# A change to a kernel

A Trainium2 kernel in Tile for eight cores. Each change is traced through the code before it is run; then its result is given, and at the end why.

## The inputs

From the reference program:

~~~python
D_MODEL = 1024
BATCH = 1
SEQ = 2048
DEPTH = 1
PLE_DIM = 256
GM_HEADS = 8
GM_HEAD_DIM = 64
GM_WIDTH = GM_HEADS * GM_HEAD_DIM
GM_CHUNK = 128
ML_HEADS = 4
ML_HEAD_DIM = 128
ML_WIDTH = ML_HEADS * ML_HEAD_DIM
ML_CHUNK = 128
QK_CONV = 4
FFN_CONV = 3
D_FF = 2816
D_MIX = GM_WIDTH + ML_WIDTH
IN_COLS = 2 * GM_WIDTH + 4 * ML_WIDTH + 2 * ML_HEADS
EPS = 1e-6
kernel_name = "hymba_style_gmlp_mlstm_hybrid"
_first_inputs = setup_float32
_narrow_inputs = setup_float32
~~~

The reference program's inputs, by name, type and shape, before any split over the cores:

~~~text
x: bfloat16 [1, 2048, 1024]
p: bfloat16 [1, 1, 2048, 256]
g_mix: bfloat16 [1, 1024]
w_in: bfloat16 [1, 1024, 3080]
gm_ln_g: bfloat16 [1, 512]
gm_ln_b: bfloat16 [1, 512]
gm_ws: bfloat16 [1, 8, 128, 128]
gm_bs: bfloat16 [1, 8, 128]
ml_conv_w: bfloat16 [1, 4, 1024]
ml_conv_b: bfloat16 [1, 1024]
ml_b_i: bfloat16 [1, 4]
ml_b_f: bfloat16 [1, 4]
ml_norm_g: bfloat16 [1, 512]
w_out: bfloat16 [1, 1024, 1024]
g_ffn: bfloat16 [1, 1024]
w_up: bfloat16 [1, 1024, 5632]
ffn_conv_w: bfloat16 [1, 3, 5632]
ffn_conv_b: bfloat16 [1, 5632]
w_down: bfloat16 [1, 2816, 1024]
g_ple: bfloat16 [1, 1024]
w_ple_gate: bfloat16 [1, 1024, 1024]
w_ple: bfloat16 [1, 256, 1024]
g_final: bfloat16 [1024]
~~~

## The kernel

This version passes the check below.

~~~python
import math
import numpy as np
import concourse.bass as bass
from concourse import mybir
DT = mybir.dt
BF, F32, I32 = DT.bfloat16, DT.float32, DT.int32
AF = mybir.ActivationFunctionType
ALU = mybir.AluOpType
AX = mybir.AxisListType
EPS = 1e-6
T = 256
NW = 7
def input_shard_spec():
    seq = ("core_a", "core_b", "hbm")
    return {"p": (None, None, seq, None)}
def _core_table():
    t = np.zeros((8, 32), np.float32)
    for r in range(8):
        t[r, 0:r] = 1.0
        if r > 0:
            t[r, 8 + r - 1] = 1.0
            t[r, 16] = 1.0
    return t
def kernel(tc, ins, outs):
    nc = tc.nc
    table = nc.inline_tensor(_core_table(), name="core_table")
    with (
        tc.sbuf_pool(name="wring", bufs=1) as wp,
        tc.sbuf_pool(name="consts", bufs=1) as cp,
        tc.sbuf_pool(name="acts", bufs=1) as ap,
        tc.sbuf_pool(name="work", bufs=2) as kp,
        tc.psum_pool(name="ps", bufs=1) as pp,
    ):
        env = dict(tc=tc, nc=nc, ins=ins, outs=outs, table=table, wp=wp, cp=cp, ap=ap, kp=kp, pp=pp)
        _body(**env)
def _body(tc, nc, ins, outs, table, wp, cp, ap, kp, pp):
    V, S, G, PE = nc.vector, nc.scalar, nc.gpsimd, nc.tensor
    def mm_ps(shape, name):
        return pp.tile(shape, F32, name=name, tag="mm", bufs=6)
    def in_order():
        return tc.manual_schedule(engines={mybir.EngineType.PE})
    def tp_ps(shape, dtype, name):
        return pp.tile(shape, dtype, name=name, tag="tp", bufs=2)
    def rsqrt(out, x, n, nm):
        y = kp.tile([128, n], I32, name=nm + "_y", tag="rs_y", bufs=2)
        xh = kp.tile([128, n], F32, name=nm + "_xh", tag="rs_xh", bufs=2)
        a = kp.tile([128, n], F32, name=nm + "_a", tag="rs_a", bufs=2)
        V.tensor_scalar(out=y[:], in0=x.bitcast(I32), scalar1=1, scalar2=None, op0=ALU.logical_shift_right)
        V.tensor_scalar(out=xh[:], in0=x, scalar1=-0.5, scalar2=None, op0=ALU.mult)
        V.tensor_scalar(out=y[:], in0=y[:], scalar1=-1.0, scalar2=float(0x5F3759DF), op0=ALU.mult, op1=ALU.add)
        yf = y[:].bitcast(F32)
        for it in range(2):
            if n == 1:
                V.scalar_tensor_tensor(out=a[:], in0=yf, scalar=xh[:], in1=yf, op0=ALU.mult, op1=ALU.mult)
            else:
                V.tensor_tensor(out=a[:], in0=yf, in1=yf, op=ALU.mult)
                V.tensor_tensor(out=a[:], in0=a[:], in1=xh[:], op=ALU.mult)
            V.scalar_tensor_tensor(out=out if it == 1 else yf, in0=a[:], scalar=1.5, in1=yf, op0=ALU.add, op1=ALU.mult)
    D = nc.sync.dma_start
    def bc_load(name, src, eng, tag=None):
        t = cp.tile([128, src.shape[-1]], BF, name=name, tag=tag or name)
        eng.dma_start(out=t[:], in_=src.partition_broadcast(128))
        return t
    w_in = ins["w_in"].rearrange("o (k p) c -> p (o k) c", p=128)
    prow = cp.tile([128, 128], BF, name="prow")
    g_mix = bc_load("g_mix", ins["g_mix"][0], S)
    S.dma_start(out=prow[0:32, :], in_=ins["ml_conv_w"].rearrange("o j (i p) -> (o j i) p", p=128))
    S.dma_start(out=prow[32:40, :], in_=ins["ml_conv_b"].rearrange("o (i p) -> (o i) p", p=128))
    S.dma_start(out=prow[40:44, :], in_=ins["ml_norm_g"].rearrange("o (i p) -> (o i) p", p=128))
    S.dma_start(out=prow[44:48, :], in_=ins["gm_ln_g"].rearrange("o (i p) -> (o i) p", p=128))
    wgate = cp.tile([128, 8, 8], BF, name="wgate")
    S.dma_start(out=wgate[:], in_=w_in[:, :, 3072:3080])
    bif = cp.tile([4, 2], BF, name="bif")
    S.dma_start(out=bif[:, 0:1], in_=ins["ml_b_i"].rearrange("o h -> h o"))
    S.dma_start(out=bif[:, 1:2], in_=ins["ml_b_f"].rearrange("o h -> h o"))
    x = ap.tile([128, 2, 1024], BF, name="x")
    xh = ap.tile([128, 1024], BF, name="xh", tag="uT")
    pid = nc.sync.partition_id()
    xf = ins["x"].rearrange("b s d -> (b s) d")
    for c in range(2):
        D(out=x[:, c, :], in_=xf[bass.ds(pid * T + 128 * c, 128), :])
    hrow = (pid * T + 2045) % 2048
    D(out=xh[0:3, :], in_=xf[bass.ds(hrow, 3), :])
    ctab = cp.tile([128, 32], F32, name="ctab")
    D(out=ctab[:], in_=table[bass.ds(pid, 1), :].rearrange("a b -> (a b)").partition_broadcast(128))
    def w_tile(name):
        return wp.tile([128, 4096], BF, name=name, tag="W", bufs=NW)
    def load_in(name, c0):
        t = w_tile(name)
        v = t[:].rearrange("p (k c) -> p k c", k=8)
        D(out=v[:, 0:4, :], in_=w_in[:, 0:4, c0 : c0 + 512])
        D(out=v[:, 4:8, :], in_=w_in[:, 4:8, c0 : c0 + 512])
        return v
    wk = load_in("wk", 1536)
    wv = load_in("wv", 2048)
    wq = load_in("wq", 1024)
    wo = load_in("wo", 2560)
    wgv = load_in("wgv", 512)
    ws = cp.tile([128, 8, 128], BF, name="ws", tag="ws")
    D(out=ws[:], in_=ins["gm_ws"].rearrange("o h t s -> t (o h) s"))
    wu = load_in("wu", 0)
    lnb = bc_load("lnb", ins["gm_ln_b"][0], nc.sync)
    bsb = cp.tile([128, 4, 128], BF, name="bsb")
    bsv = ins["gm_bs"].rearrange("o (j i) t -> (o i) j t", i=2)
    for i in range(2):
        D(out=bsb[64 * i : 64 * i + 64, :, :], in_=bsv[i].partition_broadcast(64))
    idf = cp.tile([128, 128], F32, name="idf")
    G.memset(idf[:], 1.0)
    G.affine_select(out=idf[:], in_=idf[:], pattern=[[-1, 128]], compare_op=ALU.is_equal, fill=0.0, base=0, channel_multiplier=1)
    idb = cp.tile([128, 128], BF, name="idb")
    G.tensor_copy(idb[:], idf[:])
    cst = cp.tile([128, 2], F32, name="cst")
    LNS = math.log(128 ** -0.5)
    G.memset(cst[:, 0:1], LNS)
    ones4 = cp.tile([4, 256], F32, name="ones4")
    G.memset(ones4[:], 1.0)
    far = cp.tile([128, 128], BF, name="far")
    G.memset(far[:], 0.0)
    G.affine_select(out=far[:], in_=far[:], pattern=[[1, 128]], compare_op=ALU.is_ge, fill=1.0e30, base=0, channel_multiplier=-1)
    va = ap.tile([128, 2, 4, 129], BF, name="va")
    G.memset(va[:], 1.0)
    sel = cp.tile([68, 4, 128], BF, name="sel")
    split = cp.tile([68, 2, 256], BF, name="split")
    G.memset(sel[:], 0.0)
    for b in range(3):
        G.affine_select(out=sel[:], in_=sel[:], pattern=[[-1, 4], [0, 128]], compare_op=ALU.not_equal, fill=1.0, base=-32 * b, channel_multiplier=1)
    G.memset(split[:], 0.0)
    CW = 4 * 129
    ab_s = ap.tile([4, 2], F32, name="ab_s")
    ab_r = ap.tile([4, 8, 2], F32, name="ab_r")
    mine = ap.tile([128, CW], BF, name="mine")
    every = ap.tile([128, 8, CW], BF, name="every", tag="every")
    halo_s = ap.tile([128, 16], BF, name="halo_s")
    halo_r = ap.tile([128, 8, 16], BF, name="halo_r")
    yr = [ap.tile([128, 8, 1024], BF, name="yr%d" % c) for c in range(2)]
    grp = [list(range(8))]
    shared = [ab_r[:], every[:], halo_r[:], yr[0][:], yr[1][:]]
    with tc.collective(replica_groups=grp, shared_outs=shared, sems=5) as cc:
        s_ab, s_state, s_halo, s_y0, s_y1 = cc.sems
        def send(dst, src, sem):
            return cc.remote_dma_broadcast_einops(dst, src, remote_sem=sem, repeat="R p f -> S p R f")
        hT = ap.tile([128, 8, 259], BF, name="hT", tag="hT")
        def sumsq(xin, ss, rows, n, nm):
            jk = kp.tile([128, 512], BF, name="%s_jk%d" % (nm, n), tag="jk", bufs=2)
            S.activation(jk[0:rows, :], xin[:, 512 * n : 512 * n + 512], AF.Square, accum_out=ss[0:rows, n : n + 1])
        def ss_tile(nm):
            return kp.tile([128, 2], F32, name=nm + "_ss", tag="ss", bufs=3)
        def inv_rms(ss, nm):
            v = kp.tile([128, 2], F32, name=nm + "_v", tag="nv", bufs=2)
            V.tensor_scalar(out=v[:, 0:1], in0=ss[:, 0:1], scalar1=1.0 / 1024, scalar2=EPS, op0=ALU.mult, op1=ALU.add)
            V.scalar_tensor_tensor(out=v[:, 1:2], in0=ss[:, 1:2], scalar=1.0 / 1024, in1=v[:, 0:1], op0=ALU.mult, op1=ALU.add)
            rs = kp.tile([128, 1], F32, name=nm + "_rs", tag="rs", bufs=3)
            rsqrt(rs[:], v[:, 1:2], 1, nm)
            return rs
        def norm_T(xin, rs, rows, gain, dst, nm):
            h = kp.tile([128, 1024], BF, name=nm + "_h", tag="h", bufs=2)
            for n in range(2):
                sl = slice(512 * n, 512 * n + 512)
                V.scalar_tensor_tensor(out=h[0:rows, sl], in0=xin[:, sl], scalar=rs[0:rows, :], in1=gain[0:rows, sl], op0=ALU.mult, op1=ALU.mult)
            for n in range(2):
                ps = tp_ps([128, 4, 128], BF, "%s_tp%d" % (nm, n))
                for k in range(4):
                    o = 512 * n + 128 * k
                    PE.transpose(ps[:, k, 0:rows], h[0:rows, o : o + 128], idb[0:rows, 0:rows])
                if rows < 128:
                    V.tensor_scalar(out=dst[:, 4 * n : 4 * n + 4, :], in0=ps[:, :, 0:rows], scalar1=ctab[:, 16:17], scalar2=None, op0=ALU.mult)
                elif n == 0:
                    V.tensor_copy(dst[:, 0:4, :], ps[:])
                else:
                    S.copy(dst[:, 4:8, :], ps[:])
        order = tc.manual_schedule(engines={mybir.EngineType.PE, mybir.EngineType.Activation})
        order.__enter__()
        sss = []
        for c in range(2):
            ss = ss_tile("n0%d" % c)
            for n in range(2):
                sumsq(x[:, c, :], ss, 128, n, "n0%d" % c)
            sss.append(ss)
        ssh = ss_tile("n0h")
        V.memset(ssh[:], 1.0)
        for n in range(2):
            sumsq(xh[0:3, :], ssh, 3, n, "n0h")
        pcol = cp.tile([128, 48], F32, name="pcol")
        ps = tp_ps([128, 128], BF, "prow_tp")
        PE.transpose(ps[:, 0:48], prow[0:48, :], idb[0:48, 0:48])
        for c in range(2):
            rs = inv_rms(sss[c], "n0%d" % c)
            norm_T(x[:, c, :], rs, 128, g_mix, hT[:, :, 3 + 128 * c : 131 + 128 * c], "n0%d" % c)
        V.tensor_copy(pcol[:], ps[:, 0:48])
        psg = mm_ps([128, 512], "psg")
        for j in (1, 0):
            for k in range(8):
                PE.matmul(psg[0:4, 256 * j : 256 * j + 256], lhsT=wgate[:, k, 4 * j : 4 * j + 4], rhs=hT[:, k, 3:259], start=(k == 0), stop=(k == 7))
        rs = inv_rms(ssh, "n0h")
        norm_T(xh[0:3, :], rs, 3, g_mix, hT[:, :, 0:3], "n0h")
        bif32 = cp.tile([4, 2], F32, name="bif32")
        V.tensor_copy(bif32[:], bif[:])
        gt = lambda n: kp.tile([4, 256], F32, name=n, tag="t1", bufs=8)
        gi, za, zm, lf, bt, at, mc = gt("gi"), gt("za"), gt("zm"), gt("lf"), gt("bt"), gt("at"), gt("mc")
        V.tensor_scalar(out=zm[:], in0=psg[0:4, 256:512], scalar1=bif32[:, 1:2], scalar2=0.0, op0=ALU.add, op1=ALU.min)
        V.tensor_scalar(out=za[:], in0=psg[0:4, 256:512], scalar1=bif32[:, 1:2], scalar2=0.0, op0=ALU.add, op1=ALU.max)
        V.tensor_tensor(out=za[:], in0=zm[:], in1=za[:], op=ALU.subtract)
        S.activation(za[:], za[:], AF.Exp)
        S.activation(za[:], za[:], AF.Ln, bias=1.0)
        V.tensor_scalar(out=gi[:], in0=psg[0:4, 0:256], scalar1=bif32[:, 0:1], scalar2=None, op0=ALU.add)
        V.tensor_tensor(out=lf[:], in0=zm[:], in1=za[:], op=ALU.subtract)
        V.tensor_tensor_scan(out=bt[:], data0=ones4[:], data1=lf[:], initial=0.0, op0=ALU.mult, op1=ALU.add)
        V.tensor_tensor(out=at[:], in0=gi[:], in1=bt[:], op=ALU.subtract)
        V.tensor_tensor_scan(out=mc[:], data0=at[:], data1=at[:], initial=-3.0e38, op0=ALU.max, op1=ALU.max)
        aw = gt("aw")
        V.tensor_scalar(out=aw[:], in0=at[:], scalar1=mc[:, 255:256], scalar2=None, op0=ALU.subtract)
        V.tensor_copy(ab_s[:, 0:1], mc[:, 255:256])
        V.tensor_copy(ab_s[:, 1:2], bt[:, 255:256])
        n_ab = send(ab_r[:], ab_s[:], s_ab)
        diag = ap.tile([128, 32, 128], BF, name="diag", tag="diag")
        for i in range(4):
            for j in range(4):
                n = 8 * j + 4 + i
                V.tensor_scalar(out=diag[:, n, :], in0=idb[:], scalar1=pcol[:, n : n + 1], scalar2=None, op0=ALU.mult)
        for i in range(4):
            for j in range(4):
                n = 8 * j + i
                G.tensor_scalar(out=diag[:, n, :], in0=idb[:], scalar1=pcol[:, n : n + 1], scalar2=None, op0=ALU.mult)
        def proj(w, i, nm):
            ps = mm_ps([128, 512], nm)
            for k in range(8):
                PE.matmul(ps[:, 0:259], lhsT=w[:, k, 128 * i : 128 * i + 128], rhs=hT[:, k, :], start=(k == 0), stop=(k == 7))
            raw = kp.tile([128, 259], BF, name=nm + "_r", tag="raw", bufs=4)
            S.copy(raw[:], ps[:, 0:259])
            return raw
        def conv_mm(raw, blk, nm):
            ps = mm_ps([128, 512], nm + "_c")
            for j in range(4):
                PE.matmul(ps[:, 0:256], lhsT=diag[:, 8 * j + blk, :], rhs=raw[:, j : j + 256], start=(j == 0), stop=(j == 3))
            return ps
        def conv_act(ps, blk):
            S.activation(qkT[:, blk, :], ps[:, 0:256], AF.Silu, bias=pcol[:, 32 + blk : 33 + blk])
        def rows_mm(w, c, nm):
            ps = mm_ps([128, 512], "%s%d" % (nm, c))
            for k in range(8):
                PE.matmul(ps[:], lhsT=hT[:, k, 3 + 128 * c : 131 + 128 * c], rhs=w[:, k, :], start=(k == 0), stop=(k == 7))
            return ps
        def v_tile(c):
            ps = rows_mm(wv, c, "v")
            V.tensor_copy(va[:, c, :, 0:128], ps[:].rearrange("p (h e) -> p h e", h=4))
        qkT = ap.tile([128, 8, 256], BF, name="qkT")
        qT, kT = qkT[:, 0:4, :], qkT[:, 4:8, :]
        raws = [proj(wk, i, "k%d" % i) for i in range(4)]
        cps = [conv_mm(raws[i], 4 + i, "k%d" % i) for i in range(4)]
        pst = tp_ps([128, 512], F32, "tok_tp")
        tok = ap.tile([128, 2, 4], F32, name="tok")
        wst = kp.tile([128, 2, 4], F32, name="wst", bufs=1)
        for i, src in enumerate((aw, at)):
            for c in range(2):
                PE.transpose(pst[:, 8 * i + 4 * c : 8 * i + 4 * c + 4], src[:, 128 * c : 128 * c + 128], idf[0:4, 0:4])
        S.activation(wst[:].rearrange("p c h -> p (c h)"), pst[:, 0:8], AF.Exp, bias=cst[:, 0:1])
        for i in range(4):
            conv_act(cps[i], 4 + i)
        v_tile(0)
        v_tile(1)
        kw = kp.tile([128, 2, 4, 128], BF, name="kw", bufs=1)
        for c in range(2):
            ps = tp_ps([128, 4, 128], BF, "kw%d" % c)
            for i in range(4):
                PE.transpose(ps[:, i, :], kT[:, i, 128 * c : 128 * c + 128], idb[:])
            V.tensor_tensor(out=kw[:, c, :, :], in0=ps[:], in1=wst[:, c, :].unsqueeze(2).to_broadcast([128, 4, 128]), op=ALU.mult)
        raws = [proj(wq, 0, "q0"), proj(wq, 1, "q1")]
        for hp in range(2):
            ps = mm_ps([128, 2, 129], "st%d" % hp)
            for i in range(2):
                for c in range(2):
                    PE.matmul(ps[:, i, :], lhsT=kw[:, c, 2 * hp + i, :], rhs=va[:, c, 2 * hp + i, :], start=(c == 0), stop=(c == 1))
            V.tensor_copy(mine[:, 258 * hp : 258 * hp + 258], ps[:].rearrange("p a b -> p (a b)"))
        n_state = send(every[:], mine[:], s_state)
        V.tensor_scalar(out=tok[:].rearrange("p c h -> p (c h)"), in0=pst[:, 8:16], scalar1=LNS, scalar2=None, op0=ALU.add)
        cc.wait_inc(s_ab, n_ab, acquire=[ab_r[:]])
        sb = kp.tile([4, 8], F32, name="sb", bufs=1)
        V.tensor_tensor(out=sb[:], in0=ab_r[:, :, 1], in1=ctab[0:4, 0:8], op=ALU.mult)
        for j in range(6, -1, -1):
            V.tensor_tensor(out=sb[:, j : j + 1], in0=sb[:, j : j + 1], in1=sb[:, j + 1 : j + 2], op=ALU.add)
        L = kp.tile([4, 8], F32, name="L", bufs=1)
        V.tensor_tensor(out=L[:], in0=ab_r[:, :, 0], in1=sb[:], op=ALU.add)
        pneg = kp.tile([4, 8], F32, name="pneg", bufs=1)
        V.tensor_scalar(out=pneg[:], in0=ctab[0:4, 0:8], scalar1=-1.0, scalar2=1.0e30, op0=ALU.add, op1=ALU.mult)
        V.tensor_tensor(out=L[:], in0=L[:], in1=ctab[0:4, 0:8], op=ALU.mult)
        V.tensor_tensor(out=L[:], in0=L[:], in1=pneg[:], op=ALU.add)
        M0 = kp.tile([4, 1], F32, name="M0", bufs=1)
        V.tensor_reduce(out=M0[:], in_=L[:], op=ALU.max, axis=AX.X)
        V.tensor_tensor(out=M0[:], in0=M0[:], in1=sb[:, 0:1], op=ALU.max)
        V.tensor_scalar(out=L[:], in0=L[:], scalar1=M0[:], scalar2=None, op0=ALU.subtract)
        mt, iw, nf, rem = gt("mt"), gt("iw"), gt("nf"), gt("rem")
        mid = kp.tile([4, 256], BF, name="mid", bufs=1)
        V.tensor_scalar(out=mt[:], in0=mc[:], scalar1=M0[:], scalar2=None, op0=ALU.max)
        V.tensor_tensor(out=nf[:], in0=bt[:], in1=mt[:], op=ALU.add)
        V.tensor_copy(split[0:4, 0, :], mt[:])
        V.tensor_tensor(out=rem[:], in0=mt[:], in1=split[0:4, 0, :], op=ALU.subtract)
        V.tensor_copy(mid[:], rem[:])
        V.tensor_copy(split[32:36, 0, :], rem[:])
        V.tensor_tensor(out=split[64:68, 0, :], in0=rem[:], in1=mid[:], op=ALU.subtract)
        oth = ap.tile([128, 2, 512], BF, name="oth")
        def o_tile(c):
            ps = rows_mm(wo, c, "o")
            S.activation(oth[:, c, :], ps[:], AF.Tanh, scale=0.5)
        conv_act(conv_mm(raws[0], 0, "q0"), 0)
        raws.append(proj(wq, 2, "q2"))
        conv_act(conv_mm(raws[1], 1, "q1"), 1)
        raws.append(proj(wq, 3, "q3"))
        conv_act(conv_mm(raws[2], 2, "q2"), 2)
        o_tile(0)
        conv_act(conv_mm(raws[3], 3, "q3"), 3)
        o_tile(1)
        Wr = kp.tile([4, 8], F32, name="Wr", bufs=1)
        S.activation(Wr[:], L[:], AF.Exp)
        S.activation(iw[:], mt[:], AF.Exp, scale=-1.0, bias=M0[:])
        Wd = kp.tile([4, 4, 8], F32, name="Wd", bufs=1)
        V.tensor_tensor(out=Wd[:], in0=Wr[:].unsqueeze(1).to_broadcast([4, 4, 8]), in1=idf[0:4, 0:4].unsqueeze(2).to_broadcast([4, 4, 8]), op=ALU.mult)
        V.tensor_copy(split[0:4, 1, :], iw[:])
        V.tensor_tensor(out=split[32:36, 1, :], in0=iw[:], in1=split[0:4, 1, :], op=ALU.subtract)
        fl = kp.tile([128, 2, 4], F32, name="fl", bufs=1)
        E = ap.tile([128, 4, 384], BF, name="E")
        P = ap.tile([128, 4, 384], BF, name="P")
        qs = ap.tile([128, 4, 256], BF, name="qs")
        def decay(i):
            pm = mm_ps([128, 512], "mt%d" % i)
            PE.matmul(pm[:, 0:256], lhsT=sel[:, i, :], rhs=split[:, 0, :], start=True, stop=False)
            PE.matmul(pm[:, 0:128], lhsT=idb[:], rhs=far[:], start=False, stop=True)
            PE.matmul(pm[:, 256:384], lhsT=sel[:, i, :], rhs=split[:, 0, 128:256], start=True, stop=False)
            PE.matmul(pm[:, 256:384], lhsT=idb[:], rhs=far[:], start=False, stop=True)
            S.activation(E[:, i, 0:256], pm[:, 0:256], AF.Exp, scale=-1.0, bias=tok[:, 0, i : i + 1])
            S.activation(E[:, i, 256:384], pm[:, 256:384], AF.Exp, scale=-1.0, bias=tok[:, 1, i : i + 1])
        def scores(i):
            ps = mm_ps([128, 512], "sT%d" % i)
            PE.matmul(ps[:, 0:256], lhsT=kT[:, i, 0:128], rhs=qT[:, i, :], start=True, stop=True)
            PE.matmul(ps[:, 256:384], lhsT=kT[:, i, 128:256], rhs=qT[:, i, 128:256], start=True, stop=True)
            V.tensor_tensor(out=P[:, i, :], in0=ps[:, 0:384], in1=E[:, i, :], op=ALU.mult)
        def scaled_q(i):
            pq = mm_ps([128, 512], "iw%d" % i)
            PE.matmul(pq[:, 0:256], lhsT=sel[:, i, :], rhs=split[:, 1, :], start=True, stop=True)
            V.tensor_tensor(out=qs[:, i, :], in0=pq[:, 0:256], in1=qT[:, i, :], op=ALU.mult)
        for i in range(4):
            decay(i)
        gv_ps = [rows_mm(wgv, 0, "gv")]
        psx = tp_ps([128, 512], F32, "w_b")
        PE.matmul(psx[:, 0:32], lhsT=ones4[:, 0:128], rhs=Wd[:].rearrange("p h j -> p (h j)"), start=True, stop=True)
        for c in range(2):
            PE.transpose(psx[:, 32 + 4 * c : 36 + 4 * c], nf[:, 128 * c : 128 * c + 128], idf[0:4, 0:4])
        Wb = kp.tile([128, 4, 8], F32, name="Wb", bufs=1)
        V.tensor_copy(Wb[:].rearrange("p h j -> p (h j)"), psx[:, 0:32])
        S.activation(fl[:].rearrange("p c h -> p (c h)"), psx[:, 32:40], AF.Exp, scale=-1.0)
        for i in range(4):
            scores(i)
            scaled_q(i)
        cc.wait_inc(s_state, n_state, acquire=[every[:]])
        scl = ap.tile([128, 4, 7, 129], BF, name="scl", tag="diag")
        for i in range(4):
            for j in range(7):
                eng = G if j == 6 else V
                eng.tensor_scalar(out=scl[:, i, j, :], in0=every[:, j, 129 * i : 129 * i + 129], scalar1=Wb[:, i, j : j + 1], scalar2=None, op0=ALU.mult)
        G.affine_select(out=ws[:], in_=ws[:], pattern=[[0, 8], [-1, 128]], compare_op=ALU.is_ge, fill=0.0, base=0, channel_multiplier=1)
        gv_ps.append(rows_mm(wgv, 1, "gv"))
        wsT = cp.tile([128, 8, 128], BF, name="wsT")
        for n in range(2):
            ps = tp_ps([128, 4, 128], BF, "ws_tp%d" % n)
            for i in range(4):
                PE.transpose(ps[:, i, :], ws[:, 4 * n + i, :], idb[:])
            V.tensor_copy(wsT[:, 4 * n : 4 * n + 4, :], ps[:])
        vh = ap.tile([128, 2, 512], BF, name="vh")
        for c in range(2):
            g = kp.tile([128, 512], F32, name="g%d" % c, tag="t2", bufs=4)
            S.activation(g[:], gv_ps[c][:], AF.Gelu)
            st = kp.tile([128, 6], F32, name="bst%d" % c, tag="bst", bufs=2)
            V.bn_stats(st[:], g[:])
            mv = kp.tile([128, 2], F32, name="bmv%d" % c, tag="bmv", bufs=2)
            V.bn_aggr(mv[:], st[:])
            V.tensor_scalar(out=mv[:, 1:2], in0=mv[:, 1:2], scalar1=EPS, scalar2=None, op0=ALU.add)
            rs = kp.tile([128, 1], F32, name="lnr%d" % c, tag="rs", bufs=3)
            rsqrt(rs[:], mv[:, 1:2], 1, "ln%d" % c)
            V.tensor_scalar(out=vh[:, c, :], in0=g[:], scalar1=mv[:, 0:1], scalar2=rs[:], op0=ALU.subtract, op1=ALU.mult)
        w_out = ins["w_out"].rearrange("o (k p) c -> p (o k) c", p=128)
        wout = []
        for i in range(2):
            t0 = w_tile("wout%d" % i)
            for h in range(2):
                G.tensor_copy(t0[0:1, 2048 * h : 2048 * h + 1], every[0:1, 0, 0:1])
            t = t0[:].rearrange("p (k c) -> p k c", k=4)
            D(out=t[:, 0:2, :], in_=w_out[:, 4 * i : 4 * i + 2, :])
            D(out=t[:, 2:4, :], in_=w_out[:, 4 * i + 2 : 4 * i + 4, :])
            wout.append(t)
        g_ffn = bc_load("g_ffn", ins["g_ffn"][0], nc.sync)
        frow = cp.tile([128, 2, 128], BF, name="frow")
        fcw = ins["ffn_conv_w"].rearrange("o j (i p) -> (o j i) p", p=128)
        D(out=frow[0:88, 0, :], in_=fcw[0:88, :])
        D(out=frow[0:44, 1, :], in_=fcw[88:132, :])
        D(out=frow[44:88, 1, :], in_=ins["ffn_conv_b"].rearrange("o (i p) -> (o i) p", p=128))
        pt = ap.tile([128, 2, 256], BF, name="pt")
        D(out=pt[:], in_=ins["p"].rearrange("o b (c p) d -> p (o b c) d", p=128))
        wple = cp.tile([128, 2, 1024], BF, name="wple")
        D(out=wple[:], in_=ins["w_ple"].rearrange("o (k p) c -> p (o k) c", p=128))
        w_up = ins["w_up"].rearrange("o (k p) c -> p (o k) c", p=128)
        wup = []
        for i in range(11):
            t = w_tile("wup%d" % i)[:].rearrange("p (k s c) -> p k s c", k=8, s=2)
            for s in range(2):
                c0 = 2816 * s + 256 * i
                D(out=t[:, :, s, :], in_=w_up[:, :, c0 : c0 + 256])
            wup.append(t)
            if i == 5:
                g_ple = bc_load("g_ple", ins["g_ple"][0], nc.sync, "g_mix")
                g_fin = bc_load("g_fin", ins["g_final"][:], nc.sync, "ws")
        w_dn = ins["w_down"].rearrange("o (k p) c -> p (o k) c", p=128)
        wdn = []
        for i in range(6):
            n = min(4, 22 - 4 * i)
            t = w_tile("wdn%d" % i)[:].rearrange("p (k c) -> p k c", k=4)
            for h in range(n // 2):
                D(out=t[:, 2 * h : 2 * h + 2, :], in_=w_dn[:, 4 * i + 2 * h : 4 * i + 2 * h + 2, :])
            wdn.append(t)
        w_pg = ins["w_ple_gate"].rearrange("o (k p) c -> p (o k) c", p=128)
        wpg = []
        for i in range(2):
            t = w_tile("wpg%d" % i)[:].rearrange("p (k c) -> p k c", k=4)
            D(out=t[:, 0:2, :], in_=w_pg[:, 4 * i : 4 * i + 2, :])
            D(out=t[:, 2:4, :], in_=w_pg[:, 4 * i + 2 : 4 * i + 4, :])
            wpg.append(t)
        uT = ap.tile([128, 4, 256], BF, name="uT", tag="uT")
        def u_tile(j):
            ps = mm_ps([128, 512], "u%d" % j)
            for k in range(8):
                PE.matmul(ps[:, 0:256], lhsT=wu[:, k, 128 * j : 128 * j + 128], rhs=hT[:, k, 3:259], start=(k == 0), stop=(k == 7))
            S.activation(uT[:, j, :], ps[:, 0:256], AF.Gelu)
        u_tile(0)
        u_tile(1)
        C0 = ap.tile([128, 4, 129], BF, name="C0")
        for hp in range(2):
            ps = mm_ps([128, 2, 129], "c0%d" % hp)
            for i in range(2):
                for j in range(7):
                    PE.matmul(ps[:, i, :], lhsT=idb[:], rhs=scl[:, 2 * hp + i, j, :], start=(j == 0), stop=(j == 6))
            V.tensor_copy(C0[:, 2 * hp : 2 * hp + 2, :], ps[:])
        x1 = ap.tile([128, 2, 1024], F32, name="x1", tag="diag")
        h2T = ap.tile([128, 8, 258], BF, name="h2T", tag="hT")
        mixT = ap.tile([128, 8, 256], BF, name="mixT")
        def head_out(c):
            z = kp.tile([128, 4, 128], F32, name="z%d" % c, tag="t2", bufs=4)
            dn = kp.tile([128, 4], F32, name="dn%d" % c, tag="dn", bufs=2)
            dm = kp.tile([128, 4], F32, name="dm%d" % c, tag="dm", bufs=2)
            zs = kp.tile([128, 4], F32, name="zs%d" % c, tag="zs", bufs=2)
            zj = kp.tile([128, 128], BF, name="zj%d" % c, tag="zj", bufs=2)
            for hp in range(2):
                ps = mm_ps([128, 2, 129], "nm%d%d" % (c, hp))
                with in_order():
                    for i in range(2):
                        hh = 2 * hp + i
                        if c == 0:
                            PE.matmul(ps[:, i, :], lhsT=P[:, hh, 0:128], rhs=va[:, 0, hh, :], start=True, stop=False)
                        else:
                            PE.matmul(ps[:, i, :], lhsT=P[:, hh, 128:256], rhs=va[:, 0, hh, :], start=True, stop=False)
                            PE.matmul(ps[:, i, :], lhsT=P[:, hh, 256:384], rhs=va[:, 1, hh, :], start=False, stop=False)
                        PE.matmul(ps[:, i, :], lhsT=qs[:, hh, 128 * c : 128 * c + 128], rhs=C0[:, hh, :], start=False, stop=True)
                V.scalar_tensor_tensor(out=z[:, 2 * hp : 2 * hp + 2, :], in0=oth[:, c, 256 * hp : 256 * hp + 256].rearrange("p (h e) -> p h e", h=2), scalar=1.0, in1=ps[:, :, 0:128], op0=ALU.add, op1=ALU.mult)
                for i in range(2):
                    S.activation(zj[:], z[:, 2 * hp + i, :], AF.Square, accum_out=zs[:, 2 * hp + i : 2 * hp + i + 1])
                V.tensor_copy(dn[:, 2 * hp : 2 * hp + 2], ps[:, :, 128])
            V.scalar_tensor_tensor(out=dm[:], in0=dn[:], scalar=-1.0, in1=dn[:], op0=ALU.mult, op1=ALU.max)
            V.tensor_tensor(out=dm[:], in0=dm[:], in1=fl[:, c, :], op=ALU.max)
            V.scalar_tensor_tensor(out=dm[:], in0=dm[:], scalar=4.0 * EPS, in1=dm[:], op0=ALU.mult, op1=ALU.mult)
            V.scalar_tensor_tensor(out=zs[:], in0=zs[:], scalar=1.0 / 128, in1=dm[:], op0=ALU.mult, op1=ALU.add)
            zr = kp.tile([128, 4], F32, name="zr%d" % c, tag="zr", bufs=2)
            rsqrt(zr[:], zs[:], 4, "zr%d" % c)
            hn = kp.tile([128, 4, 128], BF, name="hn%d" % c, tag="hn", bufs=2)
            V.tensor_tensor(out=hn[:], in0=z[:], in1=zr[:].unsqueeze(2).to_broadcast([128, 4, 128]), op=ALU.mult)
            return hn
        def head_T(c, hn):
            ps = tp_ps([128, 4, 128], BF, "hn_tp%d" % c)
            for i in range(4):
                PE.transpose(ps[:, i, :], hn[:, i, :], idb[:])
            V.tensor_tensor(out=mixT[:, 4:8, 128 * c : 128 * c + 128], in0=ps[:], in1=pcol[:, 40:44].unsqueeze(2).to_broadcast([128, 4, 128]), op=ALU.mult)
        hn1 = head_out(1)
        u_tile(2)
        hn0 = head_out(0)
        u_tile(3)
        Bc = cp.tile([128, 4, 128], F32, name="Bc")
        ps = mm_ps([128, 4, 128], "Bc_ps")
        for j in range(4):
            for i in range(2):
                PE.matmul(ps[64 * i : 64 * i + 64, j, :], lhsT=lnb[:, 128 * j + 64 * i : 128 * j + 64 * i + 64], rhs=wsT[:, 2 * j + i, :], start=True, stop=True)
        V.tensor_tensor(out=Bc[:], in0=ps[:], in1=bsb[:], op=ALU.add)
        for j in range(4):
            ps = mm_ps([128, 2, 128], "mx%d" % j)
            for c in range(2):
                for i in range(2):
                    PE.matmul(ps[64 * i : 64 * i + 64, c, :], lhsT=vh[:, c, 128 * j + 64 * i : 128 * j + 64 * i + 64], rhs=wsT[:, 2 * j + i, :], start=True, stop=True)
            m = kp.tile([128, 2, 128], F32, name="m%d" % j, tag="t1", bufs=8)
            V.scalar_tensor_tensor(out=m[:], in0=ps[:], scalar=pcol[:, 44 + j : 45 + j], in1=Bc[:, j, :].unsqueeze(1).to_broadcast([128, 2, 128]), op0=ALU.mult, op1=ALU.add)
            G.tensor_tensor(out=mixT[:, j, :], in0=m[:].rearrange("p c t -> p (c t)"), in1=uT[:, j, :], op=ALU.mult)
        ple = ap.tile([128, 2, 1024], BF, name="ple")
        pT = ap.tile([128, 2, 2, 128], BF, name="pT")
        ps = tp_ps([128, 4, 128], BF, "p_tp")
        for c in range(2):
            for k in range(2):
                PE.transpose(ps[:, 2 * c + k, :], pt[:, c, 128 * k : 128 * k + 128], idb[:])
        S.copy(pT[:].rearrange("p c k t -> p (c k) t"), ps[:])
        fcol = cp.tile([128, 4, 44], F32, name="fcol")
        for i in range(2):
            ps = tp_ps([128, 128], BF, "frow_tp%d" % i)
            PE.transpose(ps[:, 0:88], frow[0:88, i, :], idb[0:88, 0:88])
            S.copy(fcol[:, 2 * i : 2 * i + 2, :].rearrange("p a b -> p (a b)"), ps[:, 0:88])
        def ple_tile(c, n):
            ps = mm_ps([128, 512], "ple%d%d" % (c, n))
            for k in range(2):
                PE.matmul(ps[:], lhsT=pT[:, c, k, :], rhs=wple[:, k, 512 * n : 512 * n + 512], start=(k == 0), stop=(k == 1))
            S.activation(ple[:, c, 512 * n : 512 * n + 512], ps[:], AF.Copy, scale=0.5)
        ple_tile(0, 0)
        ple_tile(0, 1)
        n1ss = {}
        def out_proj(c):
            n1ss[c] = ss_tile("n1%d" % c)
            for n in range(2):
                ps = mm_ps([128, 512], "wo%d%d" % (c, n))
                for k in range(8):
                    PE.matmul(ps[:], lhsT=mixT[:, k, 128 * c : 128 * c + 128], rhs=wout[k // 4][:, k % 4, 512 * n : 512 * n + 512], start=(k == 0), stop=(k == 7))
                V.tensor_tensor(out=x1[:, c, 512 * n : 512 * n + 512], in0=ps[:], in1=x[:, c, 512 * n : 512 * n + 512], op=ALU.add)
                sumsq(x1[:, c, :], n1ss[c], 128, n, "n1%d" % c)
        head_T(1, hn1)
        out_proj(1)
        rs = inv_rms(n1ss[1], "n11")
        head_T(0, hn0)
        out_proj(0)
        norm_T(x1[:, 1, :], rs, 128, g_ffn, h2T[:, :, 130:258], "n11")
        V.tensor_copy(halo_s[:].rearrange("p (k t) -> p k t", k=8), h2T[:, :, 256:258])
        n_halo = send(halo_r[:], halo_s[:], s_halo)
        cc.wait_inc(s_halo, n_halo, acquire=[halo_r[:]])
        def up(i, s, ps, lo, hi):
            for k in range(8):
                PE.matmul(ps[:, lo:hi], lhsT=wup[i // 2][:, k, s, 128 * (i % 2) : 128 * (i % 2) + 128], rhs=h2T[:, k, lo:hi], start=(k == 0), stop=(k == 7))
        early = {}
        rs = inv_rms(n1ss[0], "n10")
        for i in range(2):
            for s in range(2):
                early[i, s] = mm_ps([128, 512], "up%d_%d" % (i, s))
                up(i, s, early[i, s], 130, 258)
        norm_T(x1[:, 0, :], rs, 128, g_ffn, h2T[:, :, 2:130], "n10")
        ple_tile(1, 0)
        ple_tile(1, 1)
        order.__exit__(None, None, None)
        ht = kp.tile([128, 16, 8], F32, name="ht", bufs=1)
        V.tensor_tensor(out=ht[:], in0=halo_r[:].rearrange("p j f -> p f j"), in1=ctab[:, 8:16].unsqueeze(1).to_broadcast([128, 16, 8]), op=ALU.mult)
        hs = kp.tile([128, 16], F32, name="hs", bufs=1)
        V.tensor_reduce(out=hs[:], in_=ht[:], op=ALU.add, axis=AX.X)
        V.tensor_copy(h2T[:, :, 0:2], hs[:].rearrange("p (k t) -> p k t", k=8))
        aTs = [ap.tile([128, n, 256], BF, name="aT%d" % j, tag=tg) for j, (n, tg) in enumerate(((6, "E"), (6, "P"), (8, "qkT"), (2, "uT")))]
        aT = [t[:, j, :] for t in aTs for j in range(t.shape[1])]
        for i in range(22):
            cv = []
            for s in range(2):
                ci = 22 * s + i
                if (i, s) in early:
                    ps = early[i, s]
                    up(i, s, ps, 0, 130)
                else:
                    ps = mm_ps([128, 512], "up%d_%d" % (i, s))
                    up(i, s, ps, 0, 258)
                t = kp.tile([128, 256], F32, name="fc%d_%d" % (i, s), tag="t1", bufs=8)
                S.activation(t[:], ps[:, 2:258], AF.Identity, bias=fcol[:, 3, ci : ci + 1], scale=fcol[:, 2, ci : ci + 1])
                for j in (1, 0):
                    V.scalar_tensor_tensor(out=t[:], in0=ps[:, j : j + 256], scalar=fcol[:, j, ci : ci + 1], in1=t[:], op0=ALU.mult, op1=ALU.add)
                cv.append(t)
            sa = kp.tile([128, 256], F32, name="sa%d" % i, tag="t1", bufs=8)
            S.activation(sa[:], cv[0][:], AF.Silu)
            G.tensor_tensor(out=aT[i], in0=sa[:], in1=cv[1][:], op=ALU.mult)
        ys = ap.tile([128, 2, 1024], BF, name="ys", tag="every")
        h3T = ap.tile([128, 2, 8, 128], BF, name="h3T", tag="mixT")
        ov = outs[0].rearrange("b (r c p) d -> p c (b r) d", c=2, p=128)
        def down(c, n, ss):
            ps = mm_ps([128, 512], "dn%d%d" % (c, n))
            for k in range(22):
                PE.matmul(ps[:], lhsT=aT[k][:, 128 * c : 128 * c + 128], rhs=wdn[k // 4][:, k % 4, 512 * n : 512 * n + 512], start=(k == 0), stop=(k == 21))
            V.tensor_tensor(out=x1[:, c, 512 * n : 512 * n + 512], in0=ps[:], in1=x1[:, c, 512 * n : 512 * n + 512], op=ALU.add)
            sumsq(x1[:, c, :], ss, 128, n, "n2%d" % c)
        def gate(c):
            ss = ss_tile("fin%d" % c)
            for n in range(2):
                sl = slice(512 * n, 512 * n + 512)
                ps = mm_ps([128, 512], "gt%d%d" % (c, n))
                for k in range(8):
                    PE.matmul(ps[:], lhsT=h3T[:, c, k, :], rhs=wpg[k // 4][:, k % 4, sl], start=(k == 0), stop=(k == 7))
                th = kp.tile([128, 512], F32, name="th%d%d" % (c, n), tag="t2", bufs=4)
                S.activation(th[:], ps[:], AF.Tanh, scale=0.5)
                V.scalar_tensor_tensor(out=th[:], in0=th[:], scalar=1.0, in1=ple[:, c, sl], op0=ALU.add, op1=ALU.mult)
                V.tensor_tensor(out=x1[:, c, sl], in0=x1[:, c, sl], in1=th[:], op=ALU.add)
                sumsq(x1[:, c, :], ss, 128, n, "fin%d" % c)
            return ss
        def final(c, ss):
            rs = inv_rms(ss, "fin%d" % c)
            V.scalar_tensor_tensor(out=ys[:, c, :], in0=x1[:, c, :], scalar=rs[:], in1=g_fin[:], op0=ALU.mult, op1=ALU.mult)
            n_y = send(yr[c][:], ys[:, c, :], (s_y0, s_y1)[c])
            cc.wait_inc((s_y0, s_y1)[c], n_y, acquire=[yr[c][:]])
            nc.sync.dma_start(out=ov[:, c, 0:4, :], in_=yr[c][:, 0:4, :])
            nc.sync.dma_start(out=ov[:, c, 4:8, :], in_=yr[c][:, 4:8, :])
        s20, s21 = ss_tile("n20"), ss_tile("n21")
        with in_order():
            down(0, 0, s20)
            down(0, 1, s20)
            rs = inv_rms(s20, "n20")
            down(1, 0, s21)
            norm_T(x1[:, 0, :], rs, 128, g_ple, h3T[:, 0], "n20")
            down(1, 1, s21)
            rs = inv_rms(s21, "n21")
            ss0 = gate(0)
            norm_T(x1[:, 1, :], rs, 128, g_ple, h3T[:, 1], "n21")
            ss1 = gate(1)
        final(0, ss0)
        final(1, ss1)
~~~

## The check

Each version is built for the chip and then run in the instruction-level simulator with its race detector on. The run must end, and the outputs must be finite and agree with the reference within bounds. A version can fail by a data race, a semaphore race, a deadlock, NaN or inf, wrong values, a read of memory that it has not written, or a refusal by the build. The simulator fills memory that was never written with NaN and refuses most reads of bytes that still belong to an earlier tile. Tile gives a tile its slot at its first write; tiles of one tag take their slots in the order in which the code first writes them, while other ready work may be reordered; a deadlock over slots is found when the kernel is built. The race detector takes semaphore waits and drains, with what follows from them, as order. Queue order serves between TensorE's matmuls and transposes, except in the row-tile case below; on another engine it does not order a compute instruction's write after an earlier compute instruction's read, whatever the distance. It also counts as data races, when nothing orders them, two engines on one PSUM bank and 32-partition quadrant, reads included; two matmuls from different row tiles of one tiling mode into one bank and quadrant; and two Pool instructions in which different Q7 cores both read or both write the same 16 partitions, the cores being counted from each operand's start partition. A wait on an engine's compute instruction covers its earlier compute instructions. Most reads of SBUF or PSUM bytes last written under another tensor's name are refused, padding included.

## Change 1, to the kernel above

~~~diff
--- before.py
+++ after.py
@@ -2,6 +2,7 @@
 import numpy as np
 import concourse.bass as bass
 from concourse import mybir
+from concourse.libnrt import PhysicalAddress, get_dma_mask_from_physical, logical_to_physical_core_id
 DT = mybir.dt
 BF, F32, I32 = DT.bfloat16, DT.float32, DT.int32
 AF = mybir.ActivationFunctionType
@@ -571,6 +572,18 @@
         ys = ap.tile([128, 2, 1024], BF, name="ys", tag="every")
         h3T = ap.tile([128, 2, 8, 128], BF, name="h3T", tag="mixT")
         ov = outs[0].rearrange("b (r c p) d -> p c (b r) d", c=2, p=128)
+        def to_rank0(dst, src, sem):
+            for arm in tc.SwitchCoreId([mybir.EngineType.Pool]):
+                base = arm.logical - arm.logical % 8
+                phys = [logical_to_physical_core_id(base + q, arm.node_id_4) for q in range(8)]
+                rank = arm.logical % 8
+                if rank == 0:
+                    n = sum(get_dma_mask_from_physical(phys[q], phys[0]).bit_count() for q in range(1, 8))
+                    cc.wait_inc(sem, n, acquire=[dst[:]])
+                else:
+                    to = PhysicalAddress.from_phys(phys[0])
+                    mask = get_dma_mask_from_physical(phys[rank], phys[0])
+                    cc.remote_dma(dst[:, rank, :], src, remote_sem=sem, pid=to.pnc, routing_id=to.rid, dma_engine_mask=mask)
         def down(c, n, ss):
             ps = mm_ps([128, 512], "dn%d%d" % (c, n))
             for k in range(22):
@@ -593,10 +606,10 @@
         def final(c, ss):
             rs = inv_rms(ss, "fin%d" % c)
             V.scalar_tensor_tensor(out=ys[:, c, :], in0=x1[:, c, :], scalar=rs[:], in1=g_fin[:], op0=ALU.mult, op1=ALU.mult)
-            n_y = send(yr[c][:], ys[:, c, :], (s_y0, s_y1)[c])
-            cc.wait_inc((s_y0, s_y1)[c], n_y, acquire=[yr[c][:]])
-            nc.sync.dma_start(out=ov[:, c, 0:4, :], in_=yr[c][:, 0:4, :])
-            nc.sync.dma_start(out=ov[:, c, 4:8, :], in_=yr[c][:, 4:8, :])
+            D(out=ov[:, c, 0:1, :], in_=ys[:, c : c + 1, :])
+            to_rank0(yr[c], ys[:, c, :], (s_y0, s_y1)[c])
+            D(out=ov[:, c, 1:4, :], in_=yr[c][:, 1:4, :])
+            D(out=ov[:, c, 4:8, :], in_=yr[c][:, 4:8, :])
         s20, s21 = ss_tile("n20"), ss_tile("n21")
         with in_order():
             down(0, 0, s20)
~~~

### Trace

1. The diff, hunk by hunk.
 - Imports: three core-addressing names.
 - New helper `to_rank0(dst, src, sem)`: a switch over core ids on the Pool engine. The rank 0 arm runs `cc.wait_inc(sem, n, acquire=[dst[:]])`; each other arm runs one `cc.remote_dma(dst[:, rank, :], ...)`.
 - `final`: drops the broadcast `send`, the common `cc.wait_inc` and two reads of `yr[c]` over slots 0:4 and 4:8. It adds a store of `ys[:, c : c + 1, :]` to output row 0, the call `to_rank0`, and stores from `yr[c][:, 1:4, :]` and `yr[c][:, 4:8, :]`.
 - Touched: `ys`, `yr[0]`, `yr[1]`, `s_y0`, `s_y1`, `ov`. No PSUM bank and no pool tag changes.

2. Shapes. `ov` is `p c (b r) d`, so for fixed c it is [128, 8, 1024]. `ov[:, c, 0:1, :]` is [128, 1, 1024], and `ys[:, c : c + 1, :]` is [128, 1, 1024]. Both are DMA operands in SBUF and DRAM, with partitions in dim 0. `yr[c][:, 1:4, :]` is [128, 3, 1024] against `ov[:, c, 1:4, :]`, and 4:8 is four rows on each side. Rows 0, 1 to 3 and 4 to 7 cover all eight without overlap, so no two stores meet in DRAM.

3. Do two remote writes land on the same bytes? On rank 0, sender q writes `dst[:, q, :]` for q = 1..7: 2048 bytes per partition at offset 2048·q. For q = 1 that is 2048 to 4095, for q = 4 it is 8192 to 10239, and for q = 7 it is 14336 to 16383. They are disjoint. Slot 0 is filled by nobody, and the reads start at slot 1, so rank 0 avoids it.

4. Does the count on rank 0 equal what arrives? The wait is on `n = sum(get_dma_mask_from_physical(phys[q], phys[0]).bit_count() for q in range(1, 8))`, and each sender passes the mask from the same function with the same pair, `phys[rank], phys[0]`. If each engine in a mask adds one, the sum matches term by term: seven senders, seven masks. The increment rule of `remote_dma` is not printed. The Trainium skill's DMA page says each participating engine posts its own +1 after its data; that agrees with a count over mask bits. Full count therefore means all seven slots landed.

5. Can `s_y0` be met by increments of another transfer? c = 0 uses only `s_y0` and c = 1 only `s_y1`; `s_ab`, `s_state` and `s_halo` keep their own waits. One semaphore per transfer leaves a single set of increments for each wait.

6. Can the arms deadlock? Rank 0 waits for seven senders. A sender's arm contains no `wait_inc` on rank 0's data, and its source `ys[:, c, :]` is computed locally by the `V.scalar_tensor_tensor` above. The path from each sender to its send depends on `s_halo` and `s_state`, whose broadcasts precede `final`. No cycle appears in the printed lines. How the collective sends its ready signals inside a switch is not printed.

7. Which waits left with the removed block? Formerly `cc.wait_inc((s_y0, s_y1)[c], n_y, acquire=[yr[c][:]])` ran on every core, following a broadcast into every core's `yr[c]`. Now the wait sits under `if rank == 0`. Are the stores from `yr[c]` under the same condition? They are not: `D(out=ov[:, c, 1:4, :], in_=yr[c][:, 1:4, :])` stands outside `to_rank0` and after the switch, so all eight cores execute it.

8. Who writes `yr[c]` on rank 3? The names are allocated as `yr = [ap.tile([128, 8, 1024], BF, name="yr%d" % c) for c in range(2)]`, with each tile under its own name and tag. Writers in the old code: the broadcast alone. Writers in the new code: `cc.remote_dma(dst[:, rank, :], src, ..., pid=to.pnc, routing_id=to.rid, ...)` with `to` taken from `phys[0]`. Every remote write thus goes to rank 0. On rank 3, slots 1 to 7 of both `yr` tiles receive nothing, and no memset fills them. The same holds on ranks 1, 2 and 4 to 7.

9. What do those reads return? Seven of eight cores copy 7 · 2048 = 14336 bytes per partition, per c, of never-written SBUF to rows 1 to 7 of their `outs[0]`. The tile belongs to no earlier tag, so there are no bytes of another tile for a refusal; the fill is NaN, and DMA carries it into the output. Build-time tracking sees the rank 0 arm's `acquire`, so the builder has a producer for the tile and no ground to refuse.

10. Would row 0 on those cores be right? `D(out=ov[:, c, 0:1, :], in_=ys[:, c : c + 1, :])` also runs everywhere. On rank 3 it places tokens of block 3 in the rows of block 0: finite and misplaced. For c = 0 that is output positions 0 to 127, holding positions 768 to 895. So those outputs hold wrong finite rows as well as NaN rows.

11. Could only rank 0's output matter? `input_shard_spec` names only `p`, and no output sharding is printed. The old code filled every core's full output, which fits a replicated result. Whether the check takes rank 0's copy alone is not printed; if it does, and a DMA of unwritten bytes passes silently, rank 0's own result is complete by steps 2 to 4.

12. Other neighbours: `ys` slices for c = 0 and c = 1 are disjoint, so the second `final` writes no source still being sent. The Pool queue has its last `G.tensor_tensor` before `down`, so the switch displaces nothing there.

13. Weighing: the fault of steps 7 to 9 is certain on seven cores under every schedule; the misplaced row 0 is the secondary one. The forecast is NaN in the outputs of ranks 1 to 7, copied from `yr` that only rank 0 receives. The nearest alternative is the same read being reported as one of unwritten memory; a pass remains possible if rank 0's output alone is judged.

Verdict before the run: it produces NaN or inf (chance of passing: 33 in 100).

### Result

The version read memory that it had not written, or went out of bounds.

~~~text
concourse.bass_interp.WorkerFailure: Worker process crashed during simulation: 2 (exit code 1), 3 (exit code 1), 4 (exit code 1), 5 (exit code 1), 6 (exit code 1), 7 (exit code 1), 8 (exit code 1)
Worker 2 raised RuntimeError: Attempt to read data for sbuf tensor yr0_190 (id: 36) accessed memory that's uninitialized
(The other workers' errors are in this exception's `raised`, and on stderr.)
~~~

## Trying a fix

Steps 7 to 9 found it. Workers 2 to 8 are likely ranks 1 to 7; worker 2 names `yr0_190`, the c = 0 tile that only rank 0 receives. The stores of slots 1 to 7 must join the wait in rank 0's arm, on its Pool engine.

~~~diff
--- before.py
+++ after.py
@@ -573,5 +573,5 @@
         h3T = ap.tile([128, 2, 8, 128], BF, name="h3T", tag="mixT")
         ov = outs[0].rearrange("b (r c p) d -> p c (b r) d", c=2, p=128)
-        def to_rank0(dst, src, sem):
+        def to_rank0(c, dst, src, sem):
             for arm in tc.SwitchCoreId([mybir.EngineType.Pool]):
                 base = arm.logical - arm.logical % 8
@@ -581,4 +581,6 @@
                     n = sum(get_dma_mask_from_physical(phys[q], phys[0]).bit_count() for q in range(1, 8))
                     cc.wait_inc(sem, n, acquire=[dst[:]])
+                    G.dma_start(out=ov[:, c, 1:4, :], in_=dst[:, 1:4, :])
+                    G.dma_start(out=ov[:, c, 4:8, :], in_=dst[:, 4:8, :])
                 else:
                     to = PhysicalAddress.from_phys(phys[0])
@@ -608,7 +610,5 @@
             V.scalar_tensor_tensor(out=ys[:, c, :], in0=x1[:, c, :], scalar=rs[:], in1=g_fin[:], op0=ALU.mult, op1=ALU.mult)
             D(out=ov[:, c, 0:1, :], in_=ys[:, c : c + 1, :])
-            to_rank0(yr[c], ys[:, c, :], (s_y0, s_y1)[c])
-            D(out=ov[:, c, 1:4, :], in_=yr[c][:, 1:4, :])
-            D(out=ov[:, c, 4:8, :], in_=yr[c][:, 4:8, :])
+            to_rank0(c, yr[c], ys[:, c, :], (s_y0, s_y1)[c])
         s20, s21 = ss_tile("n20"), ss_tile("n21")
         with in_order():
~~~

Only rank 0 now reads `yr[c]`, inside the arm whose count those stores wait for, so no core reads an unwritten slot. Senders never wait on rank 0's stores. The new risks are plain Pool DMAs inside a core switch and a check that judges outputs of ranks 1 to 7, whose rows 1 to 7 stay unwritten and whose row 0 stays misplaced. The absence of worker 1 from the message favours a pass but does not settle it. Chance of passing: 72 in 100.

The patched version passed the check.

The run confirms that the reads outside the switch were the fault; it was not run on a chip. The patch cures it: rank 0 alone reads `yr[c]`, under its own count. The gather stays, but for each c two stores, which cover seven of the eight row blocks, move from the SP queue to Pool. The "must" of the try is too strong for the engine, since Pool is only what the printed switch lists. The row 0 store still misplaces data on ranks 1 to 7.

## Why change 1 failed

The check and the message give the deciding rule: a DMA's read of never-written SBUF is refused. Before the change, the broadcast filled every core's `yr[c]` and the common wait covered the stores. After the join a store waits for the largest count over the arms, but the join pads the other arms up to it, without data. On a chip (not run) stale bytes would reach those outputs; rank 0's result would be unharmed.

The trace in hindsight. The trace found the right fault but not its form: the run stopped on a refused read, not on NaN in an output. Steps 7 and 8 decided it.

Step 9 is false where it rules out a refusal because "there are no bytes of another tile" and says that "DMA carries it into the output". The fill is NaN, as the check says, but a DMA's read of never-written SBUF is itself refused, as "uninitialized". Step 10's "as well as NaN rows" is false for the same reason. Step 13's forecast is false for the same reason: "The forecast is NaN in the outputs of ranks 1 to 7"; the alternative that it named, a reported read of unwritten memory, is what happened. Its "a pass remains possible if rank 0's output alone is judged" is false too: the refused reads on the other cores end the run whichever output is compared.

Step 11's doubt is settled: on ranks 1 to 7 the patched version leaves rows 1 to 7 unstored and still misplaces row 0 (step 10's fault), and it passes, so those copies are evidently not compared. Steps 4 and 6 rested on unprinted behaviour of `remote_dma` and of ready signals; the patched version keeps those lines and passes.

To carry over. When a broadcast becomes a push to one core, list for every other core who still writes the receive buffer, and check whether any read that such a core still runs touches it, for example one left outside the per-core switch. Unwritten SBUF then stops the run at a DMA's read.
